# A change to a kernel

A Trainium2 kernel in raw Bass. Each change is traced through the code before it is run; then its result is given, and at the end why.

## The inputs

From the reference program:

~~~python
D_MODEL = 1024
BATCH = 1
SEQ = 1024
DEPTH = 1
N_MIXERS = 4
RMS_EPS = 1e-6
Q_BLOCK = 128
SSD_D_INNER = 2 * D_MODEL
SSD_HEAD_DIM = 64
SSD_HEADS = SSD_D_INNER // SSD_HEAD_DIM
SSD_GROUPS = 8
SSD_HEADS_PER_GROUP = SSD_HEADS // SSD_GROUPS
SSD_STATE = 128
SSD_CONV = 4
SSD_CHUNK = 128
SSD_CONV_DIM = SSD_D_INNER + 2 * SSD_GROUPS * SSD_STATE
SSD_IN_DIM = SSD_D_INNER + SSD_CONV_DIM + SSD_HEADS
SB_HEAD_DIM = 64
SB_HEADS = D_MODEL // SB_HEAD_DIM
LRU_WIDTH = 1408
LRU_BLOCKS = 16
LRU_BLOCK_DIM = LRU_WIDTH // LRU_BLOCKS
LRU_CONV = 4
LRU_C = 8.0
DIFF_HEAD_DIM = 64
DIFF_HEADS = D_MODEL // (2 * DIFF_HEAD_DIM)
ROPE_THETA = 10000.0
MOE_GROUPS = 4
MOE_EXPERTS_PER_GROUP = 8
MOE_EXPERTS = MOE_GROUPS * MOE_EXPERTS_PER_GROUP
MOE_TOP_K = 2
MOE_FF = 512
MOE_ROW_BLOCK = 128
kernel_name = 'hybrid_ssd_stickbreak_rglru_diffattn_hmoe'
~~~

The reference program's inputs, by name, type and shape:

~~~text
x: float32 [1, 1024, 1024]
positions: int32 [1, 1024]
norm_mix: float32 [1, 1024]
norm_ffn: float32 [1, 1024]
ssd_w_in: float32 [1, 1024, 6176]
ssd_conv_w: float32 [1, 4, 4096]
ssd_conv_b: float32 [1, 4096]
ssd_dt_bias: float32 [1, 32]
ssd_a_log: float32 [1, 32]
ssd_d: float32 [1, 32]
ssd_norm: float32 [1, 2048]
ssd_w_out: float32 [1, 2048, 1024]
sb_w_in: float32 [0, 1024, 3072]
sb_w_out: float32 [0, 1024, 1024]
lru_w_in: float32 [0, 1024, 2816]
lru_conv_w: float32 [0, 4, 1408]
lru_conv_b: float32 [0, 1408]
lru_w_rg: float32 [0, 16, 88, 88]
lru_b_rg: float32 [0, 16, 88]
lru_w_ig: float32 [0, 16, 88, 88]
lru_b_ig: float32 [0, 16, 88]
lru_lambda: float32 [0, 1408]
lru_w_out: float32 [0, 1408, 1024]
diff_w_in: float32 [0, 1024, 3072]
diff_q_norm: float32 [0, 64]
diff_k_norm: float32 [0, 64]
diff_lam_q1: float32 [0, 64]
diff_lam_k1: float32 [0, 64]
diff_lam_q2: float32 [0, 64]
diff_lam_k2: float32 [0, 64]
diff_sub_norm: float32 [0, 128]
diff_w_out: float32 [0, 1024, 1024]
moe_w_group: float32 [1, 1024, 4]
moe_b_group: float32 [1, 4]
moe_w_expert: float32 [1, 1024, 32]
moe_b_expert: float32 [1, 32]
moe_w_gate: float32 [1, 32, 1024, 512]
moe_w_up: float32 [1, 32, 1024, 512]
moe_w_down: float32 [1, 32, 512, 1024]
~~~

## The kernel

This version passes the check below. Parts that the changes do not touch are left out, as marked.

~~~python
from contextlib import ExitStack
import concourse.bass as bass
from concourse import mybir
ALU = mybir.AluOpType
ACT = mybir.ActivationFunctionType
AX = mybir.AxisListType
F32 = mybir.dt.float32
F32R = mybir.dt.float32r
I32 = mybir.dt.int32
U32 = mybir.dt.uint32
P = 128
EPS = 1e-6
HEAD_DIM = 64
GROUPS = 8
R = 4
STATE = 128
TAPS = 4
GCH = R * HEAD_DIM
TILES = 6
HALF = 512
UNITS = [(0, 0), (0, 1), (1, 0), (1, 1), (2, 0), (2, 1), (3, 0), (3, 1), (4, 0), (5, 0), (4, 1), (5, 1)]
NU = len(UNITS)
PLAN = {1: [11, NU + 0], 2: [NU + 1], 3: [NU + 2, NU + 3], 4: [NU + 4], 5: [NU + 5, NU + 6],
        6: [NU + 7], 7: [NU + 8, NU + 9], 8: [NU + 10]}
CYCLE = 16
FIRST_PIECES = 2 * TILES
EARLY = {1: [("wo", 2), ("wo", 3), ("wo", 4), ("wo", 5)], 4: [(3, 10), (3, 11)], 6: [(4, 12), (4, 13)],
         7: [(5, 14), (5, 15)]}
LATE = {1: [(1, 6), (1, 7)], 2: [(2, 8), (2, 9)], 8: [(0, 16), (0, 17)]}
TILE_PLACE = [0, 6, 8, 10, 12, 14]
EG = 4
EPG = 8
NE = EG * EPG
MAXB = 52
# ... lines 35 to 41 stand in the diff
    NT = T // P
    NH = GROUPS * R
    DIN = GROUPS * GCH
    XBC = DIN
    DTC = XBC + DIN + 2 * GROUPS * STATE
    CT = (DIN + 2 * GROUPS * STATE) // P
    LASTG = GROUPS - 1
    with ExitStack() as ctx:
        def sb(name, shape, dt=F32):
            return ctx.enter_context(nc.sbuf_tensor(name, shape, dt))
        def sem(name):
            return ctx.enter_context(nc.semaphore(name))
        uTh = sb("uTh", [P, KD, T], F32R)
        uTl = sb("uTl", [P, KD, T], F32R)
        wh = sb("wh", [P, 2, KD, P], F32R)
        wl = sb("wl", [P, 2, KD, P], F32R)
        raw = sb("raw", [P, 2, 512])
        woh = sb("woh", [P, 2, D], F32R)
        wol = sb("wol", [P, 2, D], F32R)
        xr = sb("xr", [P, 2, 3 + HALF])
        v = sb("v", [P, HALF])
        xbc = sb("xbc", [P, 2, 4, T])
        zs = sb("zs", [P, 2, T])
        E = sb("E", [P, 2, R, P])
        xdt = sb("xdt", [P, 2, GCH])
        xds = sb("xds", [P, 2, GCH])
        btok = sb("btok", [P, 2, P])
        cbm = sb("cbm", [P, P])
        S = sb("S", [P, 2, GCH])
        ysb = sb("ysb", [P, GCH])
        ygf = sb("ygf", [P, 2, P])
        sq = sb("sq", [P, 2, P])
        yh = sb("yh", [P, 2, P], F32R)
        yl = sb("yl", [P, 2, P], F32R)
        ms = sb("ms", [P, 2])
        rstd = sb("rstd", [P, 2])
        dtT = sb("dtT", [P, GROUPS, NT, R])
        acum = sb("acum", [P, GROUPS, NT, R])
        eac = sb("eac", [P, GROUPS, NT, R])
        dst = sb("dst", [P, GROUPS, NT, R])
        dch = sb("dch", [P, GROUPS, NT, R])
        ident = sb("ident", [P, P])
        tri = sb("tri", [P, P])
        ones = sb("ones", [P, P])
        cw = sb("cw", [P, TAPS + 1, CT])
        dsk = sb("dsk", [P, 2 * GROUPS])
        nw = sb("nw", [P, 2 * GROUPS])
        alogb = sb("alogb", [P, NH])
        dtb = sb("dtb", [P, NH])
        ssq = sb("ssq", [P, NT])
        msx = sb("msx", [P, NT])
# ... lines 93 to 102 left out
        proj_ps = [ctx.enter_context(nc.psum_tensor(f"proj{j}", [P, 512], F32)) for j in range(2)]
        tcb_ps = [ctx.enter_context(nc.psum_tensor(f"tcb{j}", [P, 4, P], F32)) for j in range(2)]
        y_ps = ctx.enter_context(nc.psum_tensor("y_ps", [P, 2, GCH], F32))
        st_ps = ctx.enter_context(nc.psum_tensor("st_ps", [P, 2, GCH], F32))
        out_ps = [ctx.enter_context(nc.psum_tensor(f"out{j}", [P, 512], F32)) for j in range(2)]
# ... lines 108 to 135 left out
        proj_done = sem("proj_done")
# ... lines 137 to 180 left out
        def wait(eng, s, G, per, add):
            if G[0] is None and G[1] * per + add <= 0:
                return
            eng.wait_ge(s, val(G, per, add))
        def pick(ap, G):
            return ap[:, bass.ds(gidx(G), 1)] if G[0] is not None else ap[:, G[1]:G[1] + 1]
        def unit_of(G, i):
            return (nxt(G), i - NU) if i >= NU else (G, i)
        def first(G):
            return G[0] is None and G[1] == 0
        def is_last(G):
            return G[0] is None and G[1] == LASTG
        def steps(G):
            last = is_last(G)
            nolater = G[0] is None and G[1] >= LASTG - 1
            plan = {c: [i for i in PLAN[c] if not (last and i >= NU)] for c in PLAN}
# ... lines 197 to 201 left out
        def groups(eng, body):
# ... lines 203 to 205 left out
            body((None, LASTG - 1))
            body((None, LASTG))
        def unit_b(plan, c):
            return plan[c][1] if len(plan[c]) > 1 else None
        def piece_wait(eng, s, G, place, extra):
            wait(eng, s, G, CYCLE, FIRST_PIECES + place + extra)
        block = ctx.enter_context(nc.Block())
# ... lines 213 to 217 left out
        def _(sp):
            xt = x.rearrange("(i p) d -> p i d", p=P)
            for i in range(NT):
                sp.dma_start(hacc[:, i, :], xt[:, i, :]).then_inc(x_loaded[i], 16)
                if i == 0:
                    sp.dma_start(wb, norm_w.partition_broadcast(P)).then_inc(consts_loaded, 16)
                    sp.dma_start(dtb[:], dt_bias.partition_broadcast(P)).then_inc(consts_loaded, 16)
                    sp.dma_start(alogb[:], a_log.partition_broadcast(P)).then_inc(consts_loaded, 16)
                    sp.dma_start(dall, d_skip.partition_broadcast(P)).then_inc(consts_loaded, 16)
                    sp.dma_start(rows[:, 0, :], conv_w.rearrange("k (n p) -> (k n) p", p=P)).then_inc(consts_loaded, 16)
                    sp.dma_start(rows[0:CT, 1, :], conv_b.rearrange("(n p) -> n p", p=P)).then_inc(consts_loaded, 16)
                    sp.dma_start(rows[CT:CT + 2 * GROUPS, 1, :], y_norm.rearrange("(n p) -> n p", p=P)
                                 ).then_inc(consts_loaded, 16)
                    sp.dma_start(wdt.rearrange("p (k n) -> p k n", k=KD),
                                 w_in[:, DTC + NH - P:DTC + NH].rearrange("(k p) n -> p k n", p=P)).then_inc(wdt_loaded, 16)
            def column(G, t):
                if t < 2:
                    return val(G, GCH, XBC + t * P)
                if t < 4:
                    return val(G, STATE, XBC + DIN + (t - 2) * GROUPS * STATE)
                return val(G, GCH, (t - 4) * P)
            def load_tile_piece(G, t, half, slot):
                src = w_in[half * 4 * P:(half + 1) * 4 * P, bass.ds(column(G, t), P)].rearrange("(k p) n -> p k n", p=P)
                sp.dma_start(raw[:, slot, :].rearrange("p (k n) -> p k n", k=4), src).then_inc(raw_loaded[slot], 16)
            def load_piece(G, what, place):
                piece_wait(sp, w_ready, G, place, -1)
                if what == "wo":
                    j = place - (0 if is_last(G) else 2)
                    row = val(G, GCH, (j // 2) * P)
                    sp.dma_start(raw[:, place % 2, :], w_out[bass.ds(row, P), (j % 2) * 512:(j % 2) * 512 + 512]
                                 ).then_inc(raw_loaded[place % 2], 16)
                else:
                    load_tile_piece(nxt(G, 2) if place >= CYCLE else nxt(G), what, place % 2, place % 2)
            def load_e(G, c):
                wait(sp, y_mm, G, NT, c - 1)
                src = acum_dram[bass.ds(val(G, NT * R, c * R), R), :].rearrange("r l -> (r l)").partition_broadcast(P)
                sp.dma_start(E[:, c % 2].rearrange("p r l -> p (r l)"), src).then_inc(e_loaded[c % 2], 16)
            for p in range(FIRST_PIECES):
                if p >= 2:
                    sp.wait_ge(w_ready, p - 1)
                load_tile_piece((None, 0), p // 2, p % 2, p % 2)
            G0 = (None, 0)
            for j in range(2):
                sp.wait_ge(acT_sb, j + 1)
                sp.dma_start(acum_dram[j * P:(j + 1) * P, :], acs[:, j, :]).then_inc(acT_stored, 16)
            sp.wait_ge(acT_stored, 32)
            load_e(G0, 0)
            load_e(G0, 1)
            for half in range(2):
                sp.wait_ge(w_ready, FIRST_PIECES + half - 1)
                load_tile_piece((None, 1), 0, half, half)
            def body(G):
                plan, early, late = steps(G)
                last = is_last(G)
                for c in range(1, 9):
                    if c < NT - 1 or not last:
                        load_e(G, c + 1)
                    for what, place in early[c] + late[c]:
                        load_piece(G, what, place)
                    if last and c == 1:
                        wait(sp, gate_steps, G, 24, 1)
                        wait(sp, conv_steps, G, 32, 32)
# ... lines 280 to 286 stand in the diff
                    sp.dma_start(u2_dram[k * P:(k + 1) * P, :], u2[:, k % 2, :]).then_inc(u2_stored[k % 2], 16)
            groups(sp, body)
            for c in MORE:
                store_u2(router_tile(True, c, 3))
            for j in range(2):
                sp.wait_ge(u2_stored[j], 16 * NT // 2)
        @block.gpsimd
        def _(pool):
            nc.gpsimd.memset(ident[:], 0.0).then_inc(const_steps, 1)
            nc.gpsimd.memset(tri[:], 1.0).then_inc(const_steps, 1)
            nc.gpsimd.memset(ones[:], 1.0).then_inc(const_steps, 1)
            nc.gpsimd.memset(mhalf[:], -0.5).then_inc(const_steps, 1)
            nc.gpsimd.memset(S[:], 0.0).then_inc(const_steps, 1)
            nc.gpsimd.memset(xr[:], 0.0).then_inc(const_steps, 1)
            pool.wait_ge(const_steps, 6)
            nc.gpsimd.affine_select(out=ident[:], in_=ident[:], compare_op=ALU.not_equal, fill=1.0, base=0,
                                    pattern=[[-1, P]], channel_multiplier=1).then_inc(const_steps, 1)
            nc.gpsimd.affine_select(out=tri[:], in_=tri[:], compare_op=ALU.is_ge, fill=0.0, base=0,
                                    pattern=[[1, P]], channel_multiplier=-1).then_inc(const_steps, 1)
            def low(dst, src, hi):
                return nc.gpsimd.tensor_tensor(dst, src, hi.bitcast(F32), ALU.subtract)
            def tile_low(t, half, slot):
                s = (t % 2, slice(half * 4, half * 4 + 4))
                low(wl[:, s[0], s[1], :], raw[:, slot, :].rearrange("p (k n) -> p k n", k=4),
                    wh[:, s[0], s[1], :]).then_inc(w_ready, 1)
            for i in range(NT):
                pool.wait_ge(msx_done, i + 1)
                nc.gpsimd.tensor_tensor(rsx[:, i:i + 1], msx[:, i:i + 1], mhalf[:, i:i + 1], ALU.pow
                                        ).then_inc(rsx_done, 1)
            for p in range(FIRST_PIECES):
                pool.wait_ge(w_hi, p + 1)
                tile_low(p // 2, p % 2, p % 2)
            def piece(G, what, place):
                piece_wait(pool, w_hi, G, place, 1)
                if what == "wo":
                    j = place - (0 if is_last(G) else 2)
                    low(wol[:, j // 2, (j % 2) * 512:(j % 2) * 512 + 512], raw[:, place % 2, :],
                        woh[:, j // 2, (j % 2) * 512:(j % 2) * 512 + 512]).then_inc(w_ready, 1)
                else:
                    tile_low(what, place % 2, place % 2)
            for place in (0, 1):
                piece((None, 0), 0, place)
            def body(G):
                plan, early, late = steps(G)
                last = is_last(G)
                for c in range(1, 9):
                    for what, place in early[c]:
                        piece(G, what, place)
                    k = c - 1
                    wait(pool, ms_done, G, NT, k + 1)
                    nc.gpsimd.tensor_tensor(rstd[:, k % 2:k % 2 + 1], ms[:, k % 2:k % 2 + 1], mhalf[:, 0:1], ALU.pow
                                            ).then_inc(rstd_done, 1)
                    for what, place in late[c]:
                        piece(G, what, place)
# ... lines 341 to 348 left out
        def _(act):
# ... lines 350 to 353 left out
            def free_slot(G, t):
                wait(act, proj_done, G, NU, (-1, 0, 2, 4, 6, 8)[t])
            act.wait_ge(const_steps, 8)
            def square_x(i):
# ... lines 358 to 360 left out
                nc.scalar.activation(junk, hacc[:, i, :], ACT.Square, accum_out=ssq[:, i:i + 1]).then_inc(sumsq_done, 1)
# ... lines 362 to 377 left out
            def copy_unit(G, i):
# ... lines 379 to 385 left out
                wait(act, proj_done, G, NU, i + 1)
                nc.scalar.activation(xr[:, half, 3:3 + HALF], proj_ps[i % 2][:], ACT.Copy).then_inc(raw_copied, 1)
            def tanh_unit(G, i, par):
# ... lines 389 to 393 left out
                else:
                    wait(act, proj_done, G, NU, i + 1)
# ... lines 396 to 407 left out
            def gated(G, k):
                wait(act, gate_steps, G, 24, 3 * k + 3)
                nc.scalar.activation(sq[:], ygf[:], ACT.Square).then_inc(sq_done, 1)
                for t in range(2):
                    nc.scalar.activation(yh[:, t, :], ygf[:, t, :], ACT.Copy, scale=nw[:, bass.ds(val(G, 2, t), 1)]
                                         ).then_inc(yhi_done, 1)
            def piece(G, what, place):
                n = FIRST_PIECES + place
                wait(act, raw_loaded[place % 2], G, 16 * CYCLE // 2, 16 * (n // 2 + 1))
                if what == "wo":
                    j = place - (0 if is_last(G) else 2)
                    nc.scalar.activation(woh[:, j // 2, (j % 2) * 512:(j % 2) * 512 + 512], raw[:, place % 2, :],
                                         ACT.Copy).then_inc(w_hi, 1)
                else:
                    H = nxt(G, 2) if place >= CYCLE else nxt(G)
                    free_slot(H, what)
                    tile_high(what, place % 2)
# ... lines 425 to 437 left out
            def row_sums():
# ... lines 439 to 443 left out
                nc.scalar.activation(dst[:].rearrange(flat), tmp[1], ACT.Exp).then_inc(cum_act, 1)
            G0 = (None, 0)
            for i in range(10):
# ... lines 447 to 465 left out
                if half == 0 and t < 4:
                    act.wait_ge(proj_done, 2 * t + 2)
# ... lines 468 to 476 left out
            for place in (0, 1):
                act.wait_ge(raw_loaded[place], 16 * (FIRST_PIECES // 2 + 1))
                act.wait_ge(proj_done, 11)
                tile_high(0, place)
# ... lines 481 to 512 left out
            def square_h(k):
                if k is None:
                    return
                wait(act, h_steps, (None, LASTG), 2 * NT, 2 * k + 2)
                if k == 0:
                    wait(act, w_ready, (None, LASTG), CYCLE, FIRST_PIECES + 4)
                else:
                    act.wait_ge(sumsq2_done, k)
                nc.scalar.activation(junk2, hacc[:, k, :], ACT.Square, accum_out=ssq[:, k:k + 1]).then_inc(sumsq2_done, 1)
# ... lines 522 to 535 left out
        def _(dve):
            vec = nc.vector
            dve.wait_ge(consts_loaded, 16 * 7)
            def mean_square_x(i):
                dve.wait_ge(sumsq_done, i + 1)
                vec.tensor_scalar(msx[:, i:i + 1], ssq[:, i:i + 1], 1.0 / D, EPS, ALU.mult, ALU.add).then_inc(msx_done, 1)
# ... lines 542 to 552 left out
            def norm_tile(i):
# ... lines 554 to 556 left out
                vec.scalar_tensor_tensor(xn[:, i % 2, :], hacc[:, i, :], rsx[:, i:i + 1], wb, ALU.mult, ALU.mult
# ... lines 558 to 618 left out
            def conv_unit(G, i):
# ... lines 620 to 622 left out
                wait(dve, unit_final, G, NU, prev + 1)
                n = 4 * i
                tile = (G, 2, t) if t < 2 else (G, 1, 2 * GROUPS + (t - 2) * GROUPS)
                def w(k):
                    return cw[:, k, bass.ds(val(*tile), 1)]
# ... lines 628 to 633 left out
            def final_unit(G, i, par):
                t, half = UNITS[i]
                cols = slice(half * HALF, half * HALF + HALF)
                wait(dve, tanh_done, G, NU, i + 1)
                if t < 4:
                    dst, src = xbc[:, par, t, cols], v[:]
                else:
                    dst, src = zs[:, t - 4, cols], proj_ps[i % 2][:]
                vec.scalar_tensor_tensor(dst, dst, 1.0, src, ALU.add, ALU.mult).then_inc(unit_final, 1)
# ... lines 643 to 653 left out
            def prep(G, c):
# ... lines 655 to 663 left out
                vec.tensor_tensor(heads(xds[:, c % 2, :]), heads(xdt[:, c % 2, :]), spread(dst, G, c), ALU.mult
# ... lines 665 to 686 left out
            def gate(G, k):
# ... lines 688 to 690 left out
                for t in range(2):
                    vec.scalar_tensor_tensor(ygf[:, t, :], xbc[:, par, t, cols], dsk[:, bass.ds(val(G, 2, t), 1)],
                                             st_ps[:, 1, t * P:(t + 1) * P], ALU.mult, ALU.add).then_inc(gate_steps, 1)
                wait(dve, gate_steps, G, 24, 3 * k + 2)
                wait(dve, unit_final, G, NU, 10 if k < 4 else 12)
                vec.tensor_tensor(ygf[:], ygf[:], zs[:, :, cols], ALU.mult).then_inc(gate_steps, 1)
            def gated_low(G, k):
                wait(dve, yhi_done, G, 2 * NT, 2 * k + 2)
                for t in range(2):
                    vec.scalar_tensor_tensor(yl[:, t, :], ygf[:, t, :], nw[:, bass.ds(val(G, 2, t), 1)],
# ... lines 701 to 705 left out
            def add_h(G, k, n):
# ... lines 707 to 709 left out
                h = hacc[:, k, j * 512:(j + 1) * 512]
# ... lines 711 to 763 left out
            def mean_square_h(k):
                if k is not None:
                    dve.wait_ge(sumsq2_done, k + 1)
                    vec.tensor_scalar(msx[:, k:k + 1], ssq[:, k:k + 1], 1.0 / D, EPS, ALU.mult, ALU.add).then_inc(ms2_done, 1)
            def norm_h(k):
# ... lines 769 to 775 left out
                vec.scalar_tensor_tensor(u2[:, k % 2, :], hacc[:, k, :], rsx[:, k:k + 1], wb2, ALU.mult, ALU.mult
# ... lines 777 to 781 left out
            vec.tensor_copy(lg[:].rearrange("p i n -> p (i n)"), proj_ps[1][:, 0:NT * NL]).then_inc(lg_done, 1)
        @block.tensor
        def _(pe):
# ... lines 785 to 793 left out
            def unit(G, i, ks=range(KD)):
# ... lines 795 to 799 left out
                if i in (0, 1):
                    wait(pe, unit_final, G, NU, i - 1)
                elif i < 10:
                    wait(pe, raw_copied, G, 8, i - 1)
                else:
                    wait(pe, unit_final, G, NU, i - 1)
# ... lines 806 to 809 left out
                if ks[-1] == KD - 1:
                    mm.then_inc(proj_done, 1)
            def tcb(G, c):
# ... lines 813 to 815 left out
                wait(pe, unit_final, H, NU, 7 if cc < 4 else 8)
# ... lines 817 to 925 left out
            def turn_h(k, j):
# ... lines 927 to 929 left out
                wait(pe, unit_final, (None, LASTG), NU, NU)
# ... lines 931 to 951 left out
def routing(nc, lg, ridx, etab, npairs, wtok, weights, xg, zero, ident, b_group, b_expert):
    NT = lg.shape[1]
    NL = EG + NE
    NTH = NT * P // P - 1
    with ExitStack() as ctx:
        def sb(name, shape, dt=F32):
            return ctx.enter_context(nc.sbuf_tensor(name, shape, dt))
        def sem(name):
            return ctx.enter_context(nc.semaphore(name))
        def psum(name, shape):
            return ctx.enter_context(nc.psum_tensor(name, shape, F32))
        biasb = sb("biasb", [P, NL])
        ones = sb("ones2", [P, P])
        below = sb("below", [P, P])
        stats = sb("stats", [P, 4, NT])
        iota_e = sb("iota_e", [P, NE])
        rev_e = sb("rev_e", [P, NE])
        iota_b = sb("iota_b", [P, MAXB])
        iota_p = sb("iota_p", [P, P])
        thr = sb("thr", [P, NTH])
        toki = sb("toki", [P, NT])
        el = sb("el", [P, NT, NE])
        ta = sb("ta", [P, NT, NE])
        tb = sb("tb", [P, 2, NT, NE])
        M = sb("M", [P, 2, NT, NE])
        A = sb("A", [P, NT, NE])
        pre = sb("pre", [P, NT + 1, NE])
        gs = sb("gs", [P, NT, EG])
        g1 = sb("g1", [P, NT, EG])
        g2 = sb("g2", [P, NT, EG])
        s8 = sb("s8", [P, 16, NT])
        sc = sb("sc", [P, 8, 2, NT])
        cmp = sb("cmp", [P, NE * NE])
        eq = sb("eq", [P, NT, MAXB])
        src = sb("src", [P, 2, NT, 2])
        extra = sb("extra", [P, NE])
        scan = sb("scan2", [P, 2, 16 + NE])
        start = sb("start", [P, NE])
        hot = sb("hot", [P, 2 * NT, P])
        vals = sb("vals", [P, 2 * NT, 2, MAXB])
        ef = sb("ef", [P, MAXB])
        nf = sb("nf", [P, 2])
        rank_ps = psum("rank_ps", [P, NT, NE])
        cnt_ps = psum("cnt_ps", [P, NE])
        tab_ps = psum("tab_ps", [P, 2, MAXB])
        loaded = sem("loaded2")
        const_steps = sem("const_steps2")
        steps = sem("steps2")
        act_exp = sem("act_exp2")
        rank_mm = sem("rank_mm")
        hot_done = sem("hot_done")
        tab_mm = sem("tab_mm")
        block = ctx.enter_context(nc.Block())
        @block.sync
# ... lines 1006 to 1015 stand in the diff
            g.memset(below[:], 1.0).then_inc(const_steps, 1)
            g.memset(ones[:], 1.0).then_inc(const_steps, 1)
            g.memset(pre[:, 0, :], 0.0).then_inc(const_steps, 1)
            g.memset(scan[:], 0.0).then_inc(const_steps, 1)
            exact = dict(allow_small_or_imprecise_dtypes=True)
            g.iota(iota_e[:], pattern=[[1, NE]], base=0, channel_multiplier=0, **exact).then_inc(const_steps, 1)
            g.iota(rev_e[:], pattern=[[-1, NE]], base=NE, channel_multiplier=0, **exact).then_inc(const_steps, 1)
            g.iota(iota_b[:], pattern=[[1, MAXB]], base=0, channel_multiplier=0, **exact).then_inc(const_steps, 1)
            g.iota(iota_p[:], pattern=[[1, P]], base=0, channel_multiplier=0, **exact).then_inc(const_steps, 1)
            g.iota(thr[:], pattern=[[P, NTH]], base=P, channel_multiplier=0, **exact).then_inc(const_steps, 1)
            g.iota(toki[:], pattern=[[P, NT]], base=0, channel_multiplier=1, **exact).then_inc(const_steps, 1)
            pool.wait_ge(const_steps, 10)
            g.affine_select(out=below[:], in_=below[:], compare_op=ALU.is_gt, fill=0.0, base=0,
                            pattern=[[1, P]], channel_multiplier=-1).then_inc(const_steps, 1)
            g.memset(ident[:], 0.0).then_inc(const_steps, 1)
            g.memset(xg[:], 0.0).then_inc(const_steps, 1)
            g.memset(zero[:], 0).then_inc(const_steps, 1)
            pool.wait_ge(const_steps, 14)
            g.affine_select(out=ident[:], in_=ident[:], compare_op=ALU.not_equal, fill=1.0, base=0,
                            pattern=[[-1, P]], channel_multiplier=1).then_inc(const_steps, 1)
        @block.scalar
        def _(act):
            act.wait_ge(steps, 7)
            nc.scalar.activation(g2[:], g1[:], ACT.Exp).then_inc(act_exp, 1)
            act.wait_ge(steps, 24)
            nc.scalar.activation(s8[:, 7, :], s8[:, 6, :], ACT.Exp).then_inc(act_exp, 1)
        @block.tensor
        def _(pe):
            pe.wait_ge(const_steps, 11)
            pe.wait_ge(steps, 29 + NT)
            flat = "p i e -> p (i e)"
            nc.tensor.matmul(rank_ps[:].rearrange(flat), below[:], A[:].rearrange(flat), start=True, stop=False)
            nc.tensor.matmul(rank_ps[:].rearrange(flat), ones[:], pre[:, 0:NT, :].rearrange(flat), start=False, stop=True)
            nc.tensor.matmul(cnt_ps[:], ones[:], pre[:, NT, :], start=True, stop=True).then_inc(rank_mm, 1)
            for n in range(2 * NT):
                if n % 4 == 0:
                    pe.wait_ge(hot_done, n // 2 + 2)
                nc.tensor.matmul(tab_ps[:].rearrange("p v b -> p (v b)"), hot[:, n, :],
                                 vals[:, n].rearrange("p v b -> p (v b)"), start=(n == 0), stop=(n == 2 * NT - 1)
                                 ).then_inc(tab_mm, 1)
        @block.vector
        def _(dve):
            vec = nc.vector
            count = [0]
            def link(ins):
                count[0] += 1
                ins.then_inc(steps, 1)
                dve.wait_ge(steps, count[0])
            def over(ap, n):
                return ap.unsqueeze(2).to_broadcast([P, NT, n])
# ... lines 1066 to 1068 left out
            dve.wait_ge(loaded, 16 * 2)
            link(vec.tensor_tensor(lg[:], lg[:], each(biasb[:], NL), ALU.add))
            gl = lg[:, :, 0:EG]
# ... lines 1072 to 1081 left out
            for g in range(EG):
                q = slice(g * EPG, (g + 1) * EPG)
                link(vec.tensor_tensor(el[:, :, q], lg[:, :, EG + g * EPG:EG + (g + 1) * EPG],
# ... lines 1085 to 1114 left out
            c3 = cmp[:, 0:NE * NTH].rearrange("p (e j) -> p e j", e=NE)
            link(vec.tensor_tensor(c3, cnt_ps[:].unsqueeze(2).to_broadcast([P, NE, NTH]),
                                   thr[:].unsqueeze(1).to_broadcast([P, NE, NTH]), ALU.is_gt))
            link(vec.tensor_reduce(extra[:], c3, AX.X, ALU.add))
            link(vec.tensor_copy(scan[:, 0, 16:16 + NE], extra[:]))
            for n in range(5):
                a, b = scan[:, n % 2, :], scan[:, (n + 1) % 2, :]
                link(vec.tensor_tensor(b[:, 16:16 + NE], a[:, 16:16 + NE], a[:, 16 - (1 << n):16 + NE - (1 << n)], ALU.add))
            incl = scan[:, 1, 16:16 + NE]
            link(vec.tensor_tensor(start[:], incl, extra[:], ALU.subtract))
            link(vec.tensor_copy(ef[:], iota_b[:]))
            c3 = cmp[:, 0:16 * NE].rearrange("p (j e) -> p j e", j=16)
            link(vec.tensor_tensor(c3, incl.unsqueeze(1).to_broadcast([P, 16, NE]),
                                   iota_b[:, 0:16].unsqueeze(2).to_broadcast([P, 16, NE]), ALU.is_le))
            link(vec.tensor_reduce(ef[:, NE:NE + 16], c3, AX.X, ALU.add))
            link(vec.tensor_scalar(ef[:], ef[:], float(NE - 1), None, ALU.min))
            link(vec.tensor_copy(etab[:], ef[:]))
            link(vec.tensor_scalar(cmp[:, 0:8], iota_b[:, 0:8], 2.0, incl[:, NE - 1:NE], ALU.mult, ALU.is_lt))
            link(vec.tensor_reduce(nf[:, 0:1], cmp[:, 0:8], AX.X, ALU.add))
            for k in range(3):
                link(vec.tensor_scalar(npairs[:, k:k + 1], nf[:, 0:1], float(NE // 2 - 1 - k), None, ALU.add))
            def wide(ap):
                return ap.unsqueeze(1).to_broadcast([P, 2, NT, NE])
            for table, at in ((wide(rank_ps[:]), 0), (wide(each(iota_e[:], NE)), 1), (wide(each(start[:], NE)), 2)):
                link(vec.tensor_tensor(tb[:], M[:], table, ALU.mult))
                link(vec.tensor_reduce(sc[:, at], tb[:], AX.X, ALU.add))
            rank, expert, first_extra, before, block_of, place = (sc[:, n].rearrange("p c i -> p (c i)") for n in range(6))
            N = 2 * NT
            c3 = cmp[:, 0:N * NTH].rearrange("p (n j) -> p n j", n=N)
            link(vec.tensor_tensor(c3, rank.unsqueeze(2).to_broadcast([P, N, NTH]),
                                   thr[:].unsqueeze(1).to_broadcast([P, N, NTH]), ALU.is_ge))
            link(vec.tensor_reduce(before, c3, AX.X, ALU.add))
            link(vec.scalar_tensor_tensor(place, before, -float(P), rank, ALU.mult, ALU.add))
            link(vec.tensor_tensor(block_of, first_extra, before, ALU.add))
            link(vec.tensor_tensor(block_of, block_of, expert, ALU.subtract))
            link(vec.tensor_scalar(block_of, block_of, float(NE - 1), None, ALU.add))
            link(vec.tensor_scalar(before, before, 0.0, None, ALU.is_gt))
            link(vec.tensor_tensor(block_of, block_of, before, ALU.mult))
            link(vec.tensor_tensor(block_of, block_of, expert, ALU.add))
            for k in range(2):
                link(vec.tensor_scalar(src[:, k, :, 0], toki[:], -PADROW, None, ALU.add))
                link(vec.tensor_scalar(src[:, k, :, 1], toki[:], 2.0, k - PADROW, ALU.mult, ALU.add))
            for q in range(4):
                n = slice(q * 4, q * 4 + 4)
                vec.tensor_tensor(hot[:, n], iota_p[:].unsqueeze(1).to_broadcast([P, 4, P]),
                                  place[:, n].unsqueeze(2).to_broadcast([P, 4, P]), ALU.is_equal).then_inc(hot_done, 1)
                e = eq[:, (q % 2) * 4:(q % 2) * 4 + 4]
                link(vec.tensor_tensor(e, iota_b[:].unsqueeze(1).to_broadcast([P, 4, MAXB]),
                                       block_of[:, n].unsqueeze(2).to_broadcast([P, 4, MAXB]), ALU.is_equal))
                vec.tensor_tensor(vals[:, n], e.unsqueeze(2).to_broadcast([P, 4, 2, MAXB]),
                                  src[:].rearrange("p c i v -> p (c i) v")[:, n].unsqueeze(3).to_broadcast([P, 4, 2, MAXB]),
# ... lines 1166 to 1192 stand in the diff
    KF = FF // P
    NT = hacc.shape[1]
    T = NT * P
    RING = 4
    with ExitStack() as ctx:
        def sb(name, shape, dt=F32):
            return ctx.enter_context(nc.sbuf_tensor(name, shape, dt))
        def sem(name):
            return ctx.enter_context(nc.semaphore(name))
        def psum(name, shape):
            return ctx.enter_context(nc.psum_tensor(name, shape, F32))
        wh = sb("gu_hi", [P, RING, 2 * FF], F32R)
        wl = sb("gu_lo", [P, RING, 2 * FF], F32R)
        xTh = sb("xTh", [P, 2, KD, P], F32R)
        xTl = sb("xTl", [P, 2, KD, P], F32R)
        hid = sb("hid", [P, FF])
        hT = sb("hT", [P, 2, KF, P])
        yb = sb("yb", [P, 2, D])
        gidx = sb("gidx", [P, 2, 1], I32)
        sidx = sb("sidx", [P, 2, 1], I32)
        gtmp = sb("gtmp", [P, 2, 1], I32)
        stmp = sb("stmp", [P, 2, 1], I32)
        held = sb("held", [P, 2, 1], I32)
        tp = [psum(f"tp3_{j}", [P, 4, P]) for j in range(2)]
        g_ps = psum("g_ps", [P, FF])
        u_ps = psum("u_ps", [P, FF])
        hT_ps = psum("hT_ps", [P, KF, P])
        y_ps = [psum(f"y3_{j}", [P, 512]) for j in range(2)]
        y2 = [weights.gu[j // 2][:].rearrange("p a k f -> p (a k f)")[:, (j % 2) * 2 * D:(j % 2 + 1) * 2 * D]
              .rearrange("p (c d) -> p c d", c=2) for j in range(4)]
        w_hi = sem("w_hi3")
        w_lo = sem("w_lo3")
        w_used = sem("w_used3")
        d_used = sem("d_used")
        gidx_done = sem("gidx_done")
        sidx_done = sem("sidx_done")
        gathered = [sem(f"gathered{b}") for b in range(2)]
        scattered = [sem(f"scattered{b}") for b in range(2)]
        turned = sem("turned3")
        xT_hi = sem("xT_hi3")
        xT_lo = sem("xT_lo3")
        silu_done = sem("silu_done")
        hid_done = sem("hid_done")
        hT_mm = sem("hT_mm")
        hT_done = sem("hT_done3")
        y_mm = sem("y_mm3")
        y_done = sem("y_done3")
        y2_loaded = [sem(f"y2_loaded{j}") for j in range(4)]
        comb = sem("comb")
        out_stored = sem("out_stored")
        def val(p, b, per, add):
# ... lines 1244 to 1249 left out
        def wait(eng, s, p, b, per, add):
            if p[0] is None and val(p, b, per, add) <= 0:
                return
            eng.wait_ge(s, val(p, b, per, add))
# ... lines 1254 to 1263 left out
        block = ctx.enter_context(nc.Block())
        @block.sync
        def _(sp):
            def body(p, last):
                if p[0] is None and p[1] == 0:
                    return
                for b in range(2):
                    e = sp.value_load(etab[0:1, bass.ds(val(p, b, 1, 0), 1)], min_val=0, max_val=NE - 1)
                    for j in range(8):
                        wait(sp, w_lo, p, b, 8, j + 1 - 16)
                        weights.load(sp, e, b, j)
                    if p[0] is not None or b == 1:
                        load_down(p, b - 1)
            def load_down(p, b):
                e = sp.value_load(etab[0:1, bass.ds(val(p, b, 1, 0), 1)], min_val=0, max_val=NE - 1)
                for k in range(KF):
# ... lines 1280 to 1283 left out
                    weights.load(sp, e, b % 2, 8 + k)
# ... lines 1285 to 1290 left out
            for i in range(NT + 3):
# ... lines 1292 to 1295 left out
                if i >= 3:
                    sp.wait_ge(comb, 2 * (i - 2))
                    sp.dma_start(ov[:, i - 3, :], hacc[:, i - 3, :]).then_inc(out_stored, 16)
            sp.wait_ge(out_stored, 16 * NT)
        @block.gpsimd
        def _(pool):
            g = nc.gpsimd
            last_token, last_row = pool.to_reg(T - 1), pool.to_reg(2 * T - 1)
            def gather(p, b, ahead):
                par = (b + ahead) % 2
                wait(pool, turned, p, b, 2, 2 * (ahead - 1))
                g.tensor_copy(gtmp[:, par, :], ridx[:, 0, bass.ds(val(p, b, 1, ahead), 1)]).then_inc(gidx_done, 1)
# ... lines 1308 to 1311 left out
                g.indirect_dma_start(xg[:, par, :], None, u2_dram,
                                     bass.IndirectOffsetOnAxis(gidx[:, par, :].bitcast(U32), 0),
                                     bounds_check=last_token, oob_is_err=False).then_inc(gathered[par], 16)
            def scatter(p, b):
                wait(pool, scattered[b], p, 0, 8, 0)
                g.tensor_copy(stmp[:, b, :], ridx[:, 1, bass.ds(val(p, b, 1, 0), 1)]).then_inc(sidx_done, 1)
# ... lines 1318 to 1322 left out
                g.indirect_dma_start(y_dram, bass.IndirectOffsetOnAxis(sidx[:, b, :].bitcast(U32), 0), yb[:, b, :], None,
# ... lines 1324 to 1338 left out
        def _(act):
# ... lines 1340 to 1344 left out
            def split(p, b, j):
                act.wait_ge(weights.loaded[b][j], val(p, 0, 8, 16))
                wait(act, w_used, p, b, 8, j + 1 - RING)
                nc.scalar.activation(wh[:, j % RING, :], weights.gate_up(b, j), ACT.Copy).then_inc(w_hi, 1)
# ... lines 1349 to 1364 left out
        def _(pe):
# ... lines 1366 to 1374 left out
            def gate_up(p, b):
                wait(pe, xT_lo, p, b, 2, 2)
                wait(pe, hid_done, p, b, 1, 0)
                for j in range(8):
                    ps = (g_ps, u_ps)[j % 2]
                    wait(pe, w_lo, p, b, 8, j + 1)
                    for i in range(2):
                        k = j // 2 * 2 + i
                        f = slice(i * FF, (i + 1) * FF)
                        nc.tensor.matmul(ps[:], xTl[:, b, k, :], wh[:, j % RING, f], start=(k == 0), stop=False)
                        nc.tensor.matmul(ps[:], xTh[:, b, k, :], wl[:, j % RING, f], start=False, stop=False)
                        mm = nc.tensor.matmul(ps[:], xTh[:, b, k, :], wh[:, j % RING, f], start=False, stop=(k == KD - 1))
                    mm.then_inc(w_used, 1)
# ... lines 1388 to 1394 left out
            def down(p, b):
                wait(pe, hT_done, p, b, 1, 1)
                for k in range(KF):
                    pe.wait_ge(weights.loaded[b][8 + k], val(p, 0, 8, 16))
                    for j in range(2):
                        if k == 0:
                            wait(pe, y_done, p, b, 2, j - 1)
                        mm = nc.tensor.matmul(y_ps[j][:], hT[:, b, k, :], weights.d[b][:, k, j * 512:(j + 1) * 512],
# ... lines 1403 to 1407 left out
            def body(p, last):
                for b in range(2):
                    gate_up(p, b)
# ... lines 1411 to 1420 left out
        def _(dve):
# ... lines 1422 to 1425 left out
                    wait(dve, xT_hi, p, b, 2, 2 * ahead + j + 1)
                    vec.tensor_tensor(xTl[:, par, 4 * j:4 * j + 4, :], tp[j][:], xTh[:, par, 4 * j:4 * j + 4, :].bitcast(F32),
                                      ALU.subtract).then_inc(xT_lo, 1)
            def split(p, b, j):
                wait(dve, w_hi, p, b, 8, j + 1)
                vec.tensor_tensor(wl[:, j % RING, :], weights.gate_up(b, j), wh[:, j % RING, :].bitcast(F32), ALU.subtract
                                  ).then_inc(w_lo, 1)
            def y_out(p, b):
                wait(dve, scattered[b], p, 0, 8, 0)
                for j in range(2):
                    wait(dve, y_mm, p, b, 2, j + 1)
                    vec.tensor_copy(yb[:, b, j * 512:(j + 1) * 512], y_ps[j][:]).then_inc(y_done, 1)
            def body(p, last):
                for b in range(2):
                    for j in range(RING, 8):
                        split(p, b, j)
                    if b == 0 or not last:
                        for j in range(RING):
                            split(*((p, 1) if b == 0 else (shifted(p, 1), 0)), j)
                        turn_x(p, b, 1)
                    wait(dve, silu_done, p, b, 1, 1)
                    wait(dve, w_used, p, b, 8, 8)
                    vec.tensor_tensor(hid[:], hid[:], u_ps[:], ALU.mult).then_inc(hid_done, 1)
                    if b == 1:
                        y_out(p, 0)
                    elif p[0] is not None or p[1]:
                        y_out(shifted(p, -1), 1)
                    wait(dve, hT_mm, p, b, 1, 1)
                    wait(dve, y_mm, p, b, 2, -2)
                    vec.tensor_copy(hT[:, b], hT_ps[:]).then_inc(hT_done, 1)
            for j in range(RING):
                split(FIRST, 0, j)
            turn_x(FIRST, 0, 0)
            y_out(pairs(dve, body, peeled=2), 1)
            for i in range(NT):
                dve.wait_ge(y2_loaded[i % 4], 16 * (i // 4 + 1))
                for c in range(2):
                    if c:
                        dve.wait_ge(comb, 2 * i + 1)
                    vec.scalar_tensor_tensor(hacc[:, i, :], y2[i % 4][:, c, :], wtok[:, c, i:i + 1], hacc[:, i, :],
                                             ALU.mult, ALU.add).then_inc(comb, 1)
def layer(nc, x, norm_mix, norm_ffn, ssd_w_in, ssd_conv_w, ssd_conv_b, ssd_dt_bias, ssd_a_log, ssd_d, ssd_norm,
          ssd_w_out, moe_w_group, moe_b_group, moe_w_expert, moe_b_expert, moe_w_gate, moe_w_up, moe_w_down, out):
    T, D = x.shape[1:]
    with ExitStack() as ctx:
        hacc = ctx.enter_context(nc.sbuf_tensor("hacc", [P, T // P, D], F32))
        ridx = ctx.enter_context(nc.sbuf_tensor("ridx", [P, 2, MAXB], I32))
        etab = ctx.enter_context(nc.sbuf_tensor("etab", [P, MAXB], I32))
        npairs = ctx.enter_context(nc.sbuf_tensor("npairs", [P, 3], I32))
        wtok = ctx.enter_context(nc.sbuf_tensor("wtok", [P, 2, T // P], F32))
        acum_dram = nc.dram_tensor("acum_dram", [GROUPS * R * (T // P), P], F32).ap()
# ... lines 1477 to 1488 stand in the diff
        "ssd_norm", "ssd_w_out", "moe_w_group", "moe_b_group", "moe_w_expert", "moe_b_expert", "moe_w_gate",
        "moe_w_up", "moe_w_down"]
_OUTS = [((1, 1024, 1024), "float32")]
def kernel(**inputs):
    import numpy as _np
    import concourse.bacc as _bacc
    from concourse import mybir as _mybir
    from concourse.bass_utils import run_bass_kernel_spmd as _run
    nc = _bacc.Bacc("TRN2", target_bir_lowering=False, num_devices=1)
    arrays, args = {}, []
    for name in _INS:
        a = _np.ascontiguousarray(inputs[name])
        arrays[f"in_{name}_dram"] = a
        args.append(nc.dram_tensor(f"in_{name}_dram", a.shape, _mybir.dt.from_np(a.dtype), kind="ExternalInput").ap())
    for i, (shape, dtype) in enumerate(_OUTS):
        dt = _mybir.dt.from_np(_np.dtype(dtype))
        args.append(nc.dram_tensor(f"out_{i}_dram", shape, dt, kind="ExternalOutput").ap())
    layer(nc, *args)
    r = _run(nc, [arrays], core_ids=[0])
    return r.results[0]["out_0_dram"]
~~~

## The check

Each version is built for the chip and then run in the instruction-level simulator with its race detector on. The run must end, and the outputs must be finite and agree with the reference within bounds. A version can fail by a data race, a semaphore race, a deadlock, NaN or inf, wrong values, a read of memory that it has not written, or a refusal by the build. The simulator fills memory that was never written with NaN and refuses most reads of bytes that still belong to an earlier tile.

## Change 1, to the kernel above

~~~diff
--- before.py
+++ after.py
@@ -35,7 +35,34 @@
 PADROW = 8192.0
 def bcast(ap, shape):
     return ap.to_broadcast(shape)
-def mamba(nc, hacc, lg, x, norm_w, w_in, conv_w, conv_b, dt_bias, a_log, d_skip, y_norm, w_out, acum_dram,
+NPC = 12
+class Weights:
+    def __init__(self, nc, ctx, w_gate, w_up, w_down):
+        _, D, FF = w_gate.shape
+        self.src = w_gate, w_up, w_down
+        self.shape = [P, 2, D // P, FF]
+        with ExitStack() as place:
+            self.gu = [place.enter_context(nc.sbuf_tensor(f"w_gu{b}", self.shape, F32)) for b in range(2)]
+        self.loaded = [[ctx.enter_context(nc.semaphore(f"w_loaded{b}_{j}")) for j in range(NPC)] for b in range(2)]
+    def keep(self, nc, ctx):
+        _, FF, D = self.src[2].shape
+        for b in range(2):
+            ctx.enter_context(nc.sbuf_tensor(f"place_gu{b}", self.shape, F32))
+        self.d = [ctx.enter_context(nc.sbuf_tensor(f"w_d{b}", [P, FF // P, D], F32)) for b in range(2)]
+    def load(self, sp, e, b, j):
+        if j < 8:
+            n = j // 2
+            src = self.src[j % 2][bass.ds(e, 1)].rearrange("e (p k) f -> p (e k) f", p=P)[:, 2 * n:2 * n + 2, :]
+            dst = self.gu[b][:, j % 2, 2 * n:2 * n + 2, :]
+        else:
+            n = j - 8
+            src = self.src[2][bass.ds(e, 1)].rearrange("e (p k) d -> p (e k) d", p=P)[:, n:n + 1, :]
+            dst = self.d[b][:, n:n + 1, :]
+        sp.dma_start(dst, src).then_inc(self.loaded[b][j], 16)
+    def gate_up(self, b, j):
+        n = j // 2
+        return self.gu[b][:, j % 2, 2 * n:2 * n + 2, :].rearrange("p k f -> p (k f)")
+def mamba(nc, hacc, lg, weights, x, norm_w, w_in, conv_w, conv_b, dt_bias, a_log, d_skip, y_norm, w_out, acum_dram,
           norm2_w, w_group, w_expert, u2_dram):
     T, D = x.shape
     KD = D // P
@@ -280,7 +307,14 @@
                         sp.dma_start(wb2, norm2_w.partition_broadcast(P)).then_inc(router_loaded, 16)
                         sp.dma_start(wr[:, :, 0:EG], w_group.rearrange("(k p) n -> p k n", p=P)).then_inc(router_loaded, 16)
                         sp.dma_start(wr[:, :, EG:NL], w_expert.rearrange("(k p) n -> p k n", p=P)).then_inc(router_loaded, 16)
+                    if last and c >= 2:
+                        load_first_experts(c)
                     store_u2(router_tile(last, c, 3))
+            def load_first_experts(c):
+                if c == 2:
+                    wait(sp, proj_done, (None, LASTG), NU, NU)
+                for n in range(3 * (c - 2), min(3 * (c - 1), 16)):
+                    weights.load(sp, n // 8, n // 8, n % 8)
             def store_u2(k):
                 if k is not None:
                     sp.wait_ge(u2_done, k + 1)
@@ -1006,10 +1040,9 @@
         def _(sp):
             sp.dma_start(biasb[:, 0:EG], b_group.partition_broadcast(P)).then_inc(loaded, 16)
             sp.dma_start(biasb[:, EG:NL], b_expert.partition_broadcast(P)).then_inc(loaded, 16)
-            for j in range(NPC):
-                weights.load(sp, 0, 0, j)
-            for j in range(NPC):
-                weights.load(sp, 1, 1, j)
+            for b in range(2):
+                for j in range(8, NPC):
+                    weights.load(sp, b, b, j)
         @block.gpsimd
         def _(pool):
             g = nc.gpsimd
@@ -1166,27 +1199,6 @@
                                   ALU.mult).then_inc(hot_done, 1)
             dve.wait_ge(tab_mm, 2 * NT)
             link(vec.tensor_scalar(ridx[:], tab_ps[:], PADROW, None, ALU.add))
-NPC = 12
-class Weights:
-    def __init__(self, nc, ctx, w_gate, w_up, w_down):
-        _, D, FF = w_gate.shape
-        self.src = w_gate, w_up, w_down
-        self.gu = [ctx.enter_context(nc.sbuf_tensor(f"w_gu{b}", [P, 2, D // P, FF], F32)) for b in range(2)]
-        self.d = [ctx.enter_context(nc.sbuf_tensor(f"w_d{b}", [P, FF // P, D], F32)) for b in range(2)]
-        self.loaded = [[ctx.enter_context(nc.semaphore(f"w_loaded{b}_{j}")) for j in range(NPC)] for b in range(2)]
-    def load(self, sp, e, b, j):
-        if j < 8:
-            n = j // 2
-            src = self.src[j % 2][bass.ds(e, 1)].rearrange("e (p k) f -> p (e k) f", p=P)[:, 2 * n:2 * n + 2, :]
-            dst = self.gu[b][:, j % 2, 2 * n:2 * n + 2, :]
-        else:
-            n = j - 8
-            src = self.src[2][bass.ds(e, 1)].rearrange("e (p k) d -> p (e k) d", p=P)[:, n:n + 1, :]
-            dst = self.d[b][:, n:n + 1, :]
-        sp.dma_start(dst, src).then_inc(self.loaded[b][j], 16)
-    def gate_up(self, b, j):
-        n = j // 2
-        return self.gu[b][:, j % 2, 2 * n:2 * n + 2, :].rearrange("p k f -> p (k f)")
 def experts(nc, hacc, ridx, etab, npairs, wtok, weights, xg, zero, ident, u2_dram, y_dram, out):
     _, D, FF = weights.src[0].shape
     KD = D // P
@@ -1477,12 +1489,13 @@
         u2_dram = nc.dram_tensor("u2_dram", [T, D], F32).ap()
         y_dram = nc.dram_tensor("y_dram", [2 * T, D], F32).ap()
         lg = ctx.enter_context(nc.sbuf_tensor("lg", [P, T // P, EG + NE], F32))
-        mamba(nc, hacc, lg, x[0], norm_mix[0], ssd_w_in[0], ssd_conv_w[0], ssd_conv_b[0], ssd_dt_bias[0], ssd_a_log[0],
+        weights = Weights(nc, ctx, moe_w_gate[0], moe_w_up[0], moe_w_down[0])
+        mamba(nc, hacc, lg, weights, x[0], norm_mix[0], ssd_w_in[0], ssd_conv_w[0], ssd_conv_b[0], ssd_dt_bias[0], ssd_a_log[0],
               ssd_d[0], ssd_norm[0], ssd_w_out[0], acum_dram, norm_ffn[0], moe_w_group[0], moe_w_expert[0], u2_dram)
+        weights.keep(nc, ctx)
         xg = ctx.enter_context(nc.sbuf_tensor("xg", [P, 2, D], F32))
         zero = ctx.enter_context(nc.sbuf_tensor("zero", [P, 1], I32))
         ident = ctx.enter_context(nc.sbuf_tensor("ident2", [P, P], F32))
-        weights = Weights(nc, ctx, moe_w_gate[0], moe_w_up[0], moe_w_down[0])
         routing(nc, lg, ridx, etab, npairs, wtok, weights, xg, zero, ident, moe_b_group[0], moe_b_expert[0])
         experts(nc, hacc, ridx, etab, npairs, wtok, weights, xg, zero, ident, u2_dram, y_dram, out[0])
 _INS = ["x", "norm_mix", "norm_ffn", "ssd_w_in", "ssd_conv_w", "ssd_conv_b", "ssd_dt_bias", "ssd_a_log", "ssd_d",
~~~

### Trace

1. The diff, hunk by hunk.
 - Top: `Weights` and `NPC` move above `mamba`. `gu` is now taken inside a local `ExitStack` that closes at once. The `loaded` semaphores stay on the layer's `ctx`. A new `keep` takes `place_gu0/1` and `d`. `mamba` gains `weights`.
 - `mamba` sync body: `load_first_experts(c)` for the last group, `c >= 2`, 16 loads into `gu`, gated on `proj_done`.
 - `routing` sync: only pieces 8 to 11 are loaded.
 - The old class is removed from beneath `routing`.
 - `layer`: `Weights` is built before `mamba`, and `keep` is called after it.

2. Which bytes does `gu` name? `self.shape = [P, 2, D // P, FF]` = [128, 2, 8, 512], so 2·8·512·4 = 32768 bytes per partition for each of two buffers. They are taken after `lg` and released when `place` closes. `mamba` then takes, as its first printed buffers, `uTh` and `uTl`, each `[P, KD, T]` = 8·1024·4 = 32768 bytes. With scoped allocation resuming from the same place, `gu[0]` lies on `uTh` and `gu[1]` on `uTl`, with equal sizes. The intent is an early load into the projection input once that input is dead.

3. Do the bytes stay reserved after `mamba`? Its stack closes, and the next allocation is `weights.keep(nc, ctx)`, which takes two tensors of `self.shape` first. They start where `uTh` started, immediately after `lg`, so `place_gu0/1` cover `gu` exactly. `xg`, `zero`, `ident2` and all routing and expert buffers come later and cannot land on them. Between the constructor and `mamba` no other SBUF tensor is taken. This agrees with the handles kept in `self.gu`, which `gate_up` and the `y2` views use.

4. Space. During `mamba` the 64 KiB of `gu` is not held in addition, since `place` has closed. After `mamba` the same set as before is held (gu, d, xg, zero, ident2), only reordered. The peak does not grow. Semaphores: 24 `loaded` ones now coexist with `mamba`'s own; the Trainium skill gives 256 per core. The printed part of `mamba`'s set is nowhere near that limit, though the full list is left out.

5. Who reads `uTh`/`uTl` last? The printed projection path is `unit(G, i, ks)`, ending with `if ks[-1] == KD - 1: mm.then_inc(proj_done, 1)`. There are 12 units per group and 8 groups, so 96 increments. The new gate is `wait(sp, proj_done, (None, LASTG), NU, NU)`, that is 12·7 + 12 = 96. It is met only when every unit of every group has finished. An increment attached to the matmul fires on completion, and matmuls complete in program order, so earlier reads by PE, including any setup dt projection, are over too.

6. What about the setup writers, ACT for the high part and DVE for the low part? The matmuls read those bytes, so PE must already have been ordered after them for the earlier code to be race-free. The chain writer → PE → `proj_done` → SP carries the order to the DMA. The waits themselves sit in lines left out, and the diff does not alter them.

7. Could another buffer be a view onto `uTh` late in the kernel, such as `wb2`, `wr`, `u2`, `junk2` or the transposed router input? Lines 93 to 102 are left out. Printed evidence: `wb2` and `wr` are loaded at `c == 1` after `gate_steps` ≥ 24·7+1 and `conv_steps` ≥ 32·7+32. Conv covers only units 0 to 7, so neither wait proves unit 11 finished, and those two do not fit on `uTh`. `square_h(0)` waits `w_ready` at `FIRST_PIECES + 4`, the four wo pieces leaving `raw`, which matches `junk2` on `raw` (2·512 = D). `u2` of 2·D floats has the size of `wh`. No printed line puts a late value in `uTh`, but the transposed router operand's home is not shown. This remains the residual risk.

8. Can the new SP wait deadlock? SP is in order. At `c = 1` it issues `load_e(G, 2)`, the pieces of that step, which for the last group include wo, and the router loads. At `c = 2` it issues `load_e(G, 3)` before `load_first_experts(2)`; that load waits for `y_mm` at 7·8+2−1+1 = 58 or so.

9. The count in step 8 needs correcting: `load_e(G, c + 1)` with argument 3 waits `val(G, NT, 2)` = 56 + 2 = 58. The number stands, the derivation is this one. As for unit 11 of the last group, `PLAN[1]` contains 11, and filtering `i >= NU` leaves it. Its tile 5 weights are places 14 and 15, loaded in the prior group at `EARLY[7]`. Its PE wait is `unit_final` at 84 + 10, fed by DVE and ACT. None of these depends on an SP instruction after the gate. Count 96 is therefore reachable, and the E loads of later steps follow.

10. Loop by hand. c=2: n = 0,1,2. c=3: 3 to 5. c=4: 6,7,8, where 8 becomes expert 1, buffer 1, piece 0. c=5: 9 to 11. c=6: 12 to 14. c=7: range(15, 16) gives 15. c=8: range(18, 16) is empty. All 16 pieces are issued once. The gate is placed only at c=2, but one SP queue waits before issuing everything after, so later pieces are covered.

11. Counts for the consumers. Each `loaded[b][j]` gets 16 once: j<8 in `mamba`, j = 8..11 in `routing`. The expert body returns for the first pair, and its ACT waits `loaded[b][j]` ≥ `val(p, 0, 8, 16)` as before. No semaphore is shared by two first-pair DMAs. The semaphores live on the layer's `ctx`, so closing `mamba` does not release them.

12. DMAs still in flight as `mamba` ends: their destination stays reserved (step 3), nothing in `routing` touches it, and readers wait on full counts. The `d` loads start in `routing`, after the `mamba` block, although `d` overlays former `mamba` buffers; they are not moved earlier. The removed routing loads carried no wait.

13. Names and operands: `load_first_experts` is defined in the sync function before `groups(sp, body)` runs. `weights` reaches `mamba` positionally between `lg` and `x`, and the call passes it there. `bass.ds(n // 8, 1)` takes a Python integer, as the literal 0 and 1 did. Source and destination shapes match at [128, 2, 512].

14. Weighing: the riskiest new access is the DMA into `gu[0]` over `uTh` at c=2, closed by the wait for `proj_done` at 96. The unseen doubts are a late view onto `uTh`/`uTl` in left-out lines, and the use of a handle after its scope closes. The printed lines show no fault, so a pass is forecast.

Verdict before the run: it passes the check (chance of passing: 82 in 100).

### Result

The version passed the check.

## Why change 1 passed

A near version read memory that it had not written, or went out of bounds:

~~~text
RuntimeError: Attempt to read data for sbuf tensor w_gu0 (id: 12) accessed memory that's potentially conflicting with
  - xg (line 1495, 
~~~

From that version to this one:

~~~diff
--- before.py
+++ after.py
@@ -1493,8 +1493,8 @@
         mamba(nc, hacc, lg, weights, x[0], norm_mix[0], ssd_w_in[0], ssd_conv_w[0], ssd_conv_b[0], ssd_dt_bias[0], ssd_a_log[0],
               ssd_d[0], ssd_norm[0], ssd_w_out[0], acum_dram, norm_ffn[0], moe_w_group[0], moe_w_expert[0], u2_dram)
+        weights.keep(nc, ctx)
         xg = ctx.enter_context(nc.sbuf_tensor("xg", [P, 2, D], F32))
         zero = ctx.enter_context(nc.sbuf_tensor("zero", [P, 1], I32))
         ident = ctx.enter_context(nc.sbuf_tensor("ident2", [P, P], F32))
-        weights.keep(nc, ctx)
         routing(nc, lg, ridx, etab, npairs, wtok, weights, xg, zero, ident, moe_b_group[0], moe_b_expert[0])
         experts(nc, hacc, ridx, etab, npairs, wtok, weights, xg, zero, ident, u2_dram, y_dram, out[0])
~~~

It could most easily have broken on the address of `gu`. `place` closes inside the constructor, so `w_gu0` and `w_gu1` are handles to released SBUF, 2·8·512·4 = 32768 bytes per partition each. `load_first_experts` fills them during `mamba`, and `experts` reads them later through `gate_up`.

What keeps those bytes is `weights.keep(nc, ctx)` as the first allocation after `mamba`: `place_gu0` and `place_gu1` have the same `self.shape` and begin where `w_gu0` began, after `lg`.

In the near version `xg` (2·1024·4 = 8192 bytes), `zero` and `ident2` are taken first. `xg` then lies on the start of `w_gu0`, which is the conflict the message names. `g.memset(xg[:], 0.0)` would also overwrite loaded weights; what a chip would return there was not run.

The other risk, overwriting live `mamba` data, is held by `wait(sp, proj_done, (None, LASTG), NU, NU)`, which needs 7·12 + 12 = 96, every unit. That `uTh` and `uTl` are the buffers underneath is likely, from the printed order and equal sizes.

The deciding rule, that a released range loaded early through its old handle must not be written through another tensor between that load and its last read, here ensured by taking it again at the same place as the first allocation after `mamba`, comes from the code and the message.

The trace in hindsight. The forecast was right. Step 3 decided it: `keep` comes first and covers `gu`, with `xg` behind it, which is the order the near version reversed. Step 5's count of 96 closes the overwrite.

Step 7 is false where it says of `wb2` and `wr` "those two do not fit on `uTh`": they need about 1024·4 + 8·36·4 = 5248 bytes against 32768. The incomplete waits it cites are the better argument.

Step 7 otherwise rested on left-out lines, as did steps 6 and 9 for the setup ordering and PE's order. Within the simulator, the pass settles both open doubts of step 14: a late view onto `uTh` or `uTl`, and use of a handle after its scope closes.

To carry over. When a buffer is loaded early through a handle whose allocation scope has closed, check that no other tensor is written on its bytes between that load and its last read, as here by taking them again at the same place right after the intervening scope, and that the early load waits for the last accesses, reads and writes, to the bytes underneath.
